# A change to a kernel

A Trainium2 kernel in Tile. Each change is traced through the code before it is run; then its result is given, and at the end why.

## The inputs

From the reference program:

~~~python
D_MODEL = 1024
BATCH = 1
SEQ = 256
DEPTH = 2
PLE_DIM = 256
D_FF = 2752
M_HEADS = 4
M_HEAD_DIM = 256
M_WIDTH = M_HEADS * M_HEAD_DIM
M_CHUNK = 64
CONV_K = 4
A_Q_HEADS = 16
A_KV_HEADS = 4
A_HEAD_DIM = 64
A_GROUP = A_Q_HEADS // A_KV_HEADS
A_WIDTH = A_Q_HEADS * A_HEAD_DIM
A_KV_WIDTH = A_KV_HEADS * A_HEAD_DIM
WINDOW = 128
A_BLOCK = 128
EPS = 1e-6
N_IN = 4 * M_WIDTH + 2 * M_HEADS + A_WIDTH + 2 * A_KV_WIDTH + 2 * D_MODEL
D_MIX = D_MODEL
A_DIM = D_MIX // 4
A_GROUPS = 4
A_CHUNK = 128
B_HEAD_DIM = 128
B_DIM = D_MIX // 2
B_HEADS = B_DIM // B_HEAD_DIM
B_CONV = 4
B_CHUNK = 64
C_HEAD_DIM = 64
C_DIM = D_MIX - A_DIM - B_DIM
C_HEADS = C_DIM // C_HEAD_DIM
C_CONFIGS = ((128, 1), (512, 4), (2048, 16))
C_QBLOCK = 128
ROPE_THETA = 10000.0
IN_SIZES = (A_DIM, A_DIM, 3 * B_DIM, B_DIM, B_HEADS, B_HEADS, C_DIM, C_DIM, C_DIM)
D_IN = sum(IN_SIZES)
D_FF_2 = ((8 * D_MODEL // 3 + 127) // 128) * 128
N_EXPERTS = 8
TOP_K = 2
N_DENSE = (DEPTH + 1) // 2
def setup_inputs(seed=0):
    out = dict(first_inputs(seed))
    for name, value in second_inputs(seed + 1).items():
        if name != "x":
            out[name + "_2"] = value
    return out
def setup_inputs(seed=0):
    import zlib
    import numpy as np
    out = dict(_drawn_inputs(seed))
    spreads = {}
    factors = {'ffn1_norm': 2.697,
     'm_conv_b': 8.0,
     'm_igate_b': 46.714,
     'm_out_norm': 3.387,
     'a_q_norm': 8.0,
     'a_k_norm': 6.312,
     'a_sinks': 31.293,
     'ple_norm': 4.234,
     'a_ln_g_2': 26.464,
     'a_ln_b_2': 25.271,
     'a_bs_2': 22.019,
     'b_norm_g_2': 7.558}
    for name, (base, spread) in spreads.items():
        noise = np.random.default_rng([zlib.crc32(name.encode()), seed]).standard_normal(out[name].shape)
        drawn = base * np.exp(spread * noise) if base else spread * noise
        out[name] = __import__('jax').numpy.asarray(drawn.astype(out[name].dtype))
    for name, factor in factors.items():
        out[name] = (out[name] * factor).astype(out[name].dtype)
    return out
~~~

## The kernel

This version passes the check below. Parts that the changes do not touch are left out, as marked.

~~~python
from contextlib import ExitStack
import ml_dtypes
import numpy as np
import concourse.bass as bass
import concourse.tile as tile
from concourse import mybir
F32 = mybir.dt.float32
F32R = mybir.dt.float32r
BF16 = mybir.dt.bfloat16
I32 = mybir.dt.int32
AF = mybir.ActivationFunctionType
ALU = mybir.AluOpType
AX = mybir.AxisListType
D = 1024
T = 256
KD = D // 128
DEPTH = 2
FF1 = 2752
FF2 = 2816
EPS = 1e-6
NPIECE = 39
NROW = 6
NRAW = 4
NSPLIT = 6
LAG = 2
MIX1 = "vtvtotot"
def n_tiles(n):
    out, c = [], 0
    while n - c >= 1024 or n - c in (512, 768):
        out.append((c, 512))
        c += 512
    r = n - c
    if r > 512:
        a = (r // 2 + 127) // 128 * 128
        out += [(c, a), (c + a, r - a)]
    elif r:
        out.append((c, r))
    return out
def k_tiles(k):
    return [(c, min(128, k - c)) for c in range(0, k, 128)]
def group(s):
    return 4 if s > 256 else 8
def lay_cols(w, tiles=None):
    k, n = w.shape
    parts = []
    for c, s in tiles or n_tiles(n):
        gr = group(s)
        for g in range(0, k // 128, gr):
            m = min(gr, k // 128 - g)
            b = w[g * 128:(g + m) * 128, c:c + s].reshape(m, 128, s)
            parts.append(b.transpose(1, 0, 2).reshape(-1))
    return np.concatenate(parts)
def lay_rows(w):
    k, n = w.shape
    parts = []
    kt = k_tiles(k)
    for i in range(0, len(kt), 2):
        pair = kt[i:i + 2]
        if len(pair) == 2 and pair[1][1] == 128:
            b = w[pair[0][0]:pair[0][0] + 256].reshape(2, 128, n).transpose(1, 0, 2)
            parts.append(b.reshape(-1))
        else:
            for c, s in pair:
                parts.append(w[c:c + s].reshape(-1))
    return np.concatenate(parts)
class FT:
    def __init__(self, K, name, wide=False):
        self.K, self.name, self.wide, self.p = K, name, wide, {}
    def piece(self, i, b, t):
        key = (i, b // 2) if self.wide else (i, b // 4, t)
        if key not in self.p:
            for j in range(2):
                self.p[(j,) + key[1:]] = self.K.piece([128, 2, T] if self.wide else [128, 4, 128], F32R, self.name)
        return self.p[key]
    def blocks(self, i, b, m, t, w=128):
        p = self.piece(i, b, t)
        if self.wide:
            return p[:w, b % 2:b % 2 + m, t * 128:(t + 1) * 128]
        return p[:w, b % 4:b % 4 + m]
    def per(self):
        return 2 if self.wide else 4
    def stat(self, b, t, w=128):
        return tuple(self.blocks(i, b, 1, t, w).rearrange("p k t -> p (k t)") for i in range(2))
    def mov(self, b):
        return tuple(self.piece(i, b, 0)[:, b % 2] for i in range(2))
class Kernel:
    def __init__(self, tc, A, ctx):
        self.tc, self.nc, self.A = tc, tc.nc, A
        nc = self.nc
        pool = lambda name, bufs=1, **k: ctx.enter_context(tc.tile_pool(name=name, bufs=bufs, **k))
        self.cst = pool("cst")
        self.wp = pool("wp")
        self.sm = pool("sm")
        self.act = pool("act")
        self.pm = pool("pm", space=bass.MemoryType.PSUM)
        self.h = self.cst.tile([128, 2, D], F32, name="h")
        self.clock, self.tasks, self.count, self.depth = 0.0, [], 0, 0
    def spawn(self, gen, delay=0.0):
        self.count += 1
        t = [self.clock + delay, self.count, gen, False]
        self.tasks.append(t)
        return t
    def advance(self, t):
        self.depth += 1
        try:
            t[0] = self.clock + next(t[2])
        except StopIteration:
            t[3] = True
            self.tasks.remove(t)
        self.depth -= 1
    def step(self):
        while True:
            ready = [t for t in self.tasks if t[0] <= self.clock]
            if not ready:
                return
            self.advance(min(ready, key=lambda t: t[1]))
    def join(self, *ts):
        while not all(t[3] for t in ts):
            self.step()
            rest = [t for t in ts if not t[3]]
            if rest:
                self.clock = max(self.clock, min(t[0] for t in self.tasks))
    def mm(self, out, lhsT, rhs, start=True, stop=True):
        n = 1
        for d in out.shape[1:]:
            n *= d
        self.clock += max(n, 256) / 2400.0 if lhsT.dtype == F32R else max(n, 128) / 600.0
        return self.nc.tensor.matmul(out, lhsT, rhs, start=start, stop=stop)
    def tr(self, out, src):
        self.clock += 0.11
        return self.nc.tensor.transpose(out, src, self.ident)
    def load_consts(self):
        nc = self.nc
        self.ident = self.const("c_ident", 128)
        self.mhalf = self.cst.tile([128, 32], F32, name="mhalf")
        nc.vector.memset(self.mhalf, -0.5)
        warm = self.small([128, 1], "warm")
        nc.scalar.activation(warm, self.mhalf[:, 0:1], AF.Tanh)
    def load_consts_1(self):
        nc = self.nc
        self.identb = self.cst.tile([128, 128], BF16, name="identb")
        nc.vector.tensor_copy(self.identb, self.ident)
        self.le = self.const("c_le", 128)
        self.gt = self.const("c_gt", 128)
        self.band = self.const("c_band", 256, BF16)
        self.neg = self.band[:, 128:]
        self.ones = self.cst.tile([128, 128], F32, name="ones")
        nc.vector.memset(self.ones, 1.0)
        self.kz = [self.cst.tile([128, 2, T], F32, name=f"kz{j}") for j in range(4)]
        for p in self.kz:
            for c in range(2):
                nc.gpsimd.memset(p[64 - 64 * c:128 - 64 * c, c], 0.0)
    def load_consts_2(self):
        self.cos = self.const("c_cos", 128).rearrange("p (t d) -> p t d", t=2)
        self.sin = self.const("c_sin", 128).rearrange("p (t d) -> p t d", t=2)
        self.dmask = self.const("c_dmask", 256, BF16)
        self.dnum = self.const("c_dnum", 256, BF16)
        self.lev = self.const("c_lev", 128, BF16)
        self.levT = self.const("c_levT", 7 * 128, BF16).rearrange("p (l s) -> p l s", s=128)
        self.iota = self.const("c_iota", 256)
        self.before = self.const("c_before", 64, BF16).rearrange("p (e j) -> p e j", j=8)
    def const(self, name, n, dt=F32):
        t = self.cst.tile([128, n], dt, name=name)
        self.nc.scalar.dma_start(t, self.A[name])
        return t
    def piece(self, shape, dt=F32, name="pc"):
        return self.act.tile(shape, dt, tag="pc", name=name, bufs=NPIECE)
    def row(self, shape):
        return self.act.tile(shape, F32, tag="row", name="row", bufs=NROW)
    def t1(self, shape, name="t1", dt=F32):
        return self.act.tile(shape, dt, tag="t1", name=name, bufs=6)
    def small(self, shape, tag, bufs=1, dt=F32):
        return self.sm.tile(shape, dt, tag=tag, name=tag, bufs=bufs)
    def ps(self):
        tag = "pw" if self.depth else "ps"
        return self.pm.tile([128, 512], F32, tag=tag, name=tag, bufs=4)
    def bcast_row(self, src, n, tag=None, eng=None):
        out = []
        for c in range(0, n, 512):
            m = min(512, n - c)
            t = self.row([128, m]) if tag is None else self.small([128, m], tag)
            (eng or self.nc.scalar).dma_start(t, bass.AP(tensor=src.tensor, offset=src.offset + c, ap=[[0, 128], [1, m]]))
            out.append(t)
        return out if tag is None else out[0]
    def chunk(self, src, off, p, m, s):
        nc = self.nc
        f = m * s
        raw = self.wp.tile([128, 2048], F32, tag="raw", name="raw", bufs=NRAW)
        nc.sync.dma_start(raw[:p, :f], bass.AP(tensor=src.tensor, offset=src.offset + off, ap=[[f, p], [1, f]]))
        out = []
        step = max(1, 1024 // s)
        for j in range(0, m, step):
            n = min(step, m - j)
            wh = self.wp.tile([128, 1024], F32R, tag="wh", name="wh", bufs=NSPLIT)
            wl = self.wp.tile([128, 1024], F32R, tag="wl", name="wl", bufs=NSPLIT)
            r = raw[:p, j * s:(j + n) * s]
            nc.scalar.activation(wh[:p, :n * s], r, AF.Copy)
            nc.vector.tensor_tensor(wl[:p, :n * s], r, wh[:p, :n * s].bitcast(F32), op=ALU.subtract)
            out += [(wh[:p, i * s:(i + 1) * s], wl[:p, i * s:(i + 1) * s]) for i in range(n)]
        return out
    def chunks_cols(self, src, off, k, tiles):
        for i, (c, s) in enumerate(tiles):
            gr = group(s)
            for g in range(0, k // 128, gr):
                m = min(gr, k // 128 - g)
                w = self.chunk(src, off, 128, m, s)
                off += 128 * m * s
                yield i, [(g + j,) + w[j] for j in range(m)]
    def chunks_rows(self, src, off, k, n):
        kt = k_tiles(k)
        for i in range(0, len(kt), 2):
            pair = kt[i:i + 2]
            if len(pair) == 2 and pair[1][1] == 128:
                w = self.chunk(src, off, 128, 2, n)
                off += 256 * n
                yield [(i + j, 128) + w[j] for j in range(2)]
            else:
                for j, (c, s) in enumerate(pair):
                    w = self.chunk(src, off, s, 1, n)
                    off += s * n
                    yield [(i + j, s) + w[0]]
    def mm3(self, ps, a, b, start, stop):
        self.mm(ps, a[0], b[0], start, False)
        self.mm(ps, a[0], b[1], False, False)
        self.mm(ps, a[1], b[0], False, stop)
    def rstd(self, out, var):
        n = 1
        for s in out.shape[1:]:
            n *= s
        e = self.mhalf[:, :n]
        if len(out.shape) == 3:
            e = e.rearrange("p (a b) -> p a b", b=out.shape[2])
        self.nc.gpsimd.tensor_tensor(out, var, e, op=ALU.pow)
    def split(self, dst, b0, m, t, ps, last=128):
        nc = self.nc
        b = b0
        while b < b0 + m:
            n = min(dst.per() - b % dst.per(), b0 + m - b)
            w = 128
            if last != 128 and b + n == b0 + m:
                if n > 1:
                    n -= 1
                else:
                    w = last
            hi, lo = dst.blocks(0, b, n, t, w), dst.blocks(1, b, n, t, w)
            p3 = ps[:w, (b - b0) * 128:(b - b0 + n) * 128].rearrange("p (k t) -> p k t", t=128)
            nc.scalar.activation(hi, p3, AF.Copy)
            nc.vector.tensor_tensor(lo, p3, hi.bitcast(F32), op=ALU.subtract)
            b += n
    def to_T(self, src, n, dst, b0, t, last=128):
        ps = self.ps()
        for j in range(n):
            w = last if j == n - 1 else 128
            self.tr(ps[:w, j * 128:(j + 1) * 128], src[:, j * 128:j * 128 + w])
        self.split(dst, b0, n, t, ps, last)
    def norm_prep(self, gain, wide=False, eng=None):
        nc = self.nc
        gb = self.bcast_row(gain, D, eng=eng)
        x = FT(self, "x", wide)
        def chain(t):
            ss = self.small([128, 2], "ss", 4)
            junk = self.piece([128, D], BF16, "junk")
            nc.scalar.activation(junk, self.h[:, t], AF.Square, accum_out=ss[:, 0:1])
            nc.vector.tensor_scalar(ss[:, 0:1], ss[:, 0:1], 1.0 / D, EPS, op0=ALU.mult, op1=ALU.add)
            self.rstd(ss[:, 1:2], ss[:, 0:1])
            xn = []
            for c in range(2):
                xn.append(self.piece([128, 512], F32, "xn"))
                nc.vector.scalar_tensor_tensor(xn[c], self.h[:, t, c * 512:(c + 1) * 512], ss[:, 1:2], gb[c], op0=ALU.mult, op1=ALU.mult)
            yield 1.5
            for c in range(2):
                self.to_T(xn[c], 4, x, 4 * c, t)
                yield 0.0
            yield 1.0
        return self.prep(x, chain)
    def raw_prep(self, wide=False):
        x = FT(self, "x", wide)
        def chain(t):
            yield 1.0
            for c in range(2):
                self.to_T(self.h[:, t, c * 512:(c + 1) * 512], 4, x, 4 * c, t)
                yield 0.0
            yield 1.0
        return self.prep(x, chain)
    def prep(self, x, chain):
        x.chain, x.task = chain, {}
        return x
    def go(self, x, t, delay=0.0):
        if x is not None:
            x.task[t] = self.spawn(x.chain(t), delay)
    def need(self, x, *ts):
        for t in ts:
            if t in getattr(x, "task", {}):
                self.join(x.task[t])
    def stream(self, chunks, n, use):
        pend = []
        for i, ch in enumerate(chunks):
            use(0, ch)
            self.step()
            pend.append(ch)
            while len(pend) > (LAG if i < LAG or i >= n - LAG else 1):
                use(1, pend.pop(0))
                self.step()
        for ch in pend:
            use(1, ch)
            self.step()
    def proj(self, x, src, off, k, tiles, evac):
        nk = k // 128
        ps = {}
        def use(t, c):
            i, ch = c
            s = tiles[i][1]
            self.need(x, t)
            if ch[0][0] == 0:
                ps[i, t] = self.ps()
            for kk, wh, wl in ch:
                self.mm3(ps[i, t][:, :s], x.stat(kk, t), (wh, wl), kk == 0, kk == nk - 1)
            if ch[-1][0] == nk - 1:
                evac(i, t, ps.pop((i, t))[:, :s])
        self.stream(self.chunks_cols(src, off, k, tiles), sum((nk + group(s) - 1) // group(s) for c, s in tiles), use)
    def proj_T(self, x, src, off, k, tiles, evac):
        self.need(x, 0, 1)
        for i, ch in self.chunks_cols(src, off, k, tiles):
            ps = self.ps()
            s = tiles[i][1]
            for c in range(0, s, 128):
                w = min(128, s - c)
                for kk, wh, wl in ch:
                    self.mm3(ps[:w, 2 * c:2 * c + T], (wh[:, c:c + w], wl[:, c:c + w]), x.mov(kk), kk == 0, kk == k // 128 - 1)
            evac(i, ps)
            self.step()
    def rows_proj(self, x, src, k, evac):
        nb = (k + 127) // 128
        ps = {}
        def use(t, ch):
            self.need(x, t)
            for kk, p, wh, wl in ch:
                if kk == 0:
                    ps[t] = [self.ps() for n in range(2)]
                if ("blk", kk, t) in getattr(x, "task", {}):
                    self.join(x.task["blk", kk, t])
                for n in range(2):
                    self.mm3(ps[t][n], x.stat(kk, t, p), (wh[:, n * 512:(n + 1) * 512], wl[:, n * 512:(n + 1) * 512]),
                             kk == 0, kk == nb - 1)
            if ch[-1][0] == nb - 1:
                evac(t, ps.pop(t))
        self.stream(self.chunks_rows(src, 0, k, D), (nb + 1) // 2 + (1 if k % 128 else 0), use)
    def ffn(self, x, gate, down, ff, evac_down):
        nc = self.nc
        tiles = n_tiles(ff)
# ... lines 351 to 353 left out
        def chain(g, n, b, t, last):
            yield 1.2
            self.to_T(g, n, hT, b, t, last=last)
            yield 1.0
# ... lines 358 to 374 left out
    def add_h(self, scale, nxt):
        def ev(t, ps):
            for n in range(2):
                hs = self.h[:, t, n * 512:(n + 1) * 512]
                self.nc.vector.scalar_tensor_tensor(hs, ps[n], scale, hs, op0=ALU.mult, op1=ALU.add)
            self.go(nxt, t, 1.0)
        return ev
    def conv_silu2(self, out, ps, w, b):
        nc = self.nc
        y = self.t1([128, T], "cy")
        if b is None:
            nc.scalar.activation(y, ps, AF.Copy, scale=w[:, 3:4])
        else:
            nc.scalar.activation(y, ps, AF.Identity, scale=w[:, 3:4], bias=b)
# ... lines 389 to 409 left out
    def row_scale(self, ss, shape, scale, eps, tag):
        r = self.small(shape, tag, 2)
        self.nc.vector.tensor_scalar(r, ss, scale, eps, op0=ALU.mult, op1=ALU.add)
        o = self.small(shape, tag + "o", 2)
        self.rstd(o, r)
        return o
    def swa(self, za, l, haT):
        nc, A, v = self.nc, self.A, self.nc.vector
# ... lines 418 to 422 left out
        def prep(t):
# ... lines 424 to 446 left out
            for j in range(4):
                for c in range(2):
                    p = slice(64 * c, 64 * c + 64)
                    nc.scalar.activation(kz[j][p, c, t * 128:(t + 1) * 128], ps[p, j * 128:(j + 1) * 128], AF.Copy, scale=gq[p, 1:2])
            for b in range(0, 8, 4):
                ps = self.ps()
# ... lines 453 to 456 left out
                for j in (0, 2):
# ... lines 458 to 460 left out
                    nc.scalar.activation(aqT[g][:, :, t * 128:(t + 1) * 128],
                                         ps[:, j * 128:(j + 2) * 128].rearrange("p (j t) -> p j t", t=128), AF.Copy, scale=gq[:, 0:1])
            yield 4.0
        pT = {}
        def unit(t, kv, u, last):
# ... lines 466 to 480 left out
            v.tensor_scalar(nm, mx, -1.0, None, op0=ALU.mult)
            v.tensor_tensor(es, sinks[:, h0:h0 + nh], mx, op=ALU.subtract)
            for j in range(nh):
                nc.scalar.activation(s[:, j], p3[:, j], AF.Exp, bias=nm[:, j:j + 1], scale=0.125, accum_out=den[:, j:j + 1])
# ... lines 485 to 503 left out
        def lane(i):
            for n, un in enumerate(units):
                if n % 2 == i:
                    yield from unit(*un)
# ... lines 508 to 512 left out
        def whole():
            ts = [self.spawn(prep(t)) for t in range(2)]
            while not all(t[3] for t in ts):
                yield 0.5
            ts = [self.spawn(lane(i), 1.5 * i) for i in range(2)]
            while not all(t[3] for t in ts):
                yield 0.5
        return whole()
    def trans_p(self, s, nh, t, pt, u):
        ps = self.ps()
        for b in range(t + 1):
            for j in range(nh):
                self.tr(ps[:, (b * nh + j) * 128:(b * nh + j + 1) * 128], s[:, j, b * 128:(b + 1) * 128])
        for b in range(t + 1):
            self.nc.scalar.activation(pt[b][:, u:u + nh], ps[:, b * nh * 128:(b + 1) * nh * 128].rearrange("p (j t) -> p j t", t=128), AF.Copy)
    def mlstm_decay(self, za, l, P, m):
        nc, A, v = self.nc, self.A, self.nc.vector
# ... lines 530 to 537 left out
        v.tensor_scalar(x, x, 0.0, None, op0=ALU.min)
        v.tensor_tensor(g[:, :, 4:8], x3, sp.rearrange("p (t h) -> p t h", h=4), op=ALU.subtract)
        G = [self.piece([128, 4, 128], F32, "G") for t in range(2)]
        for t in range(2):
# ... lines 542 to 552 left out
        for t in range(2):
            c = slice(4 * t, 4 * t + 4)
            p = [self.piece([128, 4, 128], F32, "mP") for _ in range(t + 1)]
            P.append(p)
            v.tensor_copy(m[:, 0, c], Fp[:, c])
            d = [self.ps() for _ in range(t + 1)]
# ... lines 559 to 572 left out
    def mlstm(self, qT, kT, vt, P, m, so, t, hmT):
# ... lines 574 to 586 left out
        for b in range(t + 1):
# ... lines 588 to 590 left out
            s = self.piece([128, 4, 128], F32, "sT")
            nc.scalar.activation(s, ps.rearrange("p (h k) -> p h k", k=128), AF.Copy)
            sT.append(s)
        if t:
            v.tensor_tensor(den, den, d2, op=ALU.add)
# ... lines 596 to 600 left out
        for h0 in range(0, 4, 2):
            num = self.ps()
            nums.append(num)
            for j in range(2):
                h = h0 + j
# ... lines 606 to 623 left out
    def hybrid_mix(self, l, x, nxt):
        nc, A = self.nc, self.A
        w = A["w_in"][l]
        off = 0
        P2 = lambda n: [[self.piece([128, 512], F32, n) for _ in range(2)] for _ in range(2)]
        tiles = [(0, 392), (392, 384), (776, 384), (1160, 384)]
# ... lines 630 to 632 left out
        def ev(i, t, ps):
            za[t][i] = self.piece([128, tiles[i][1]], F32, "za")
            nc.scalar.activation(za[t][i], ps, AF.Copy)
        self.proj(x, w, off, D, tiles, ev)
        off += D * 1544
# ... lines 638 to 647 left out
        def ev_qk(c, ps):
            qk[c // 2] = self.piece([128, 2, T], F32, "qk")
            for j in range(2):
                self.conv_silu2(qk[c // 2][:, j], ps[:, j * T:(j + 1) * T], cw[:, c + j], cw[:, c + j, 4:5])
        def ev_v(i, t, ps):
            vt[t][i] = self.piece([128, 512], F32, "vt")
            nc.scalar.activation(vt[t][i], ps, AF.Copy)
        def ev_o(i, t, ps):
            o = tho[t][i] = self.piece([128, 512], F32, "tho")
            nc.scalar.activation(o, ps, AF.Tanh, scale=0.5)
            nc.vector.scalar_tensor_tensor(o, o, 1.0, gn[i], op0=ALU.add, op1=ALU.mult)
# ... lines 659 to 671 left out
        def ev(i, t, ps):
            gates[t][i] = self.piece([128, 512], F32, "gate")
            nc.scalar.activation(gates[t][i], ps, AF.Tanh, scale=0.5)
        self.proj(x, w, off, D, t512 * 2, ev)
        self.join(swa)
        def ev(i, t, ps):
            o = gates[t][i]
            nc.vector.scalar_tensor_tensor(o, o, 1.0, ps, op0=ALU.add, op1=ALU.mult)
# ... lines 680 to 682 left out
        def chain(o, i, t):
            yield 1.5
            self.to_T(o, 4, mT, 4 * i, t)
            yield 1.0
        def ev(i, t, ps):
            o, u = gates[t][i], gates[t][2 + i]
            nc.vector.scalar_tensor_tensor(u, u, 1.0, ps, op0=ALU.add, op1=ALU.mult)
            nc.vector.tensor_tensor(o, o, u, op=ALU.add)
            task = self.spawn(chain(o, i, t))
            for j in range(4):
                mT.task["blk", 4 * i + j, t] = task
# ... lines 694 to 696 left out
    def ple(self, l, x, nxt):
        nc, A = self.nc, self.A
# ... lines 699 to 701 left out
        hi, lo = pT.piece(0, 0, 0), pT.piece(1, 0, 0)
        nc.scalar.activation(hi, pr, AF.Copy)
        nc.vector.tensor_tensor(lo, pr, hi.bitcast(F32), op=ALU.subtract)
        pp = [[None] * 2 for _ in range(2)]
        def ev(i, t, ps):
            pp[t][i] = self.piece([128, 512], F32, "pp")
            nc.scalar.activation(pp[t][i], ps, AF.Copy)
        self.proj(pT, A["ple_proj_w"][l], 0, 256, [(0, 512), (512, 512)], ev)
        def ev(t, ps):
            for n in range(2):
                h = self.h[:, t, n * 512:(n + 1) * 512]
                th = self.piece([128, 512], F32, "th")
                nc.scalar.activation(th, ps[n], AF.Tanh, scale=0.5)
                nc.vector.scalar_tensor_tensor(th, th, 1.0, pp[t][n], op0=ALU.add, op1=ALU.mult)
                nc.vector.scalar_tensor_tensor(h, th, 0.5, h, op0=ALU.mult, op1=ALU.add)
            self.go(nxt, t, 2.5)
# ... lines 718 to 746 left out
    def dilated(self, zc, yT, y0):
# ... lines 748 to 751 left out
        for t in range(2):
            parts = [(zc[t][0][:, 8:264], 0), (zc[t][0][:, 264:388], 256), (zc[t][1][:, :132], 380)]
            z = self.piece([128, 8, 64], F32, "rz")
            zf = z.rearrange("p h d -> p (h d)")
            zs.append(zf)
            for p, c in parts:
                nc.scalar.activation(zf[:, c:c + p.shape[-1]], p, AF.Copy)
            r = self.piece([128, 8, 64], F32, "rp")
            for c in range(2):
# ... lines 761 to 765 left out
        for t in range(2):
# ... lines 767 to 770 left out
            p3 = ps.rearrange("p (j t) -> p j t", t=128)
            nc.scalar.activation(qT[:, :, t * 128:(t + 1) * 128], p3[:, :2], AF.Copy)
            for j in range(2):
                for c in range(2):
                    p = slice(64 * c, 64 * c + 64)
                    nc.scalar.activation(kz[j][p, c, t * 128:(t + 1) * 128], p3[p, 2 + j], AF.Copy)
            yield 1.5
        def unit(t, u, pt):
# ... lines 779 to 800 left out
        def out(t, pt):
            o = self.ps()
            for j in range(2):
                for c in range(2):
                    h = 2 * j + c
                    for b in range(t + 1):
                        self.mm(o[64 * c:64 * c + 64, j * 128:(j + 1) * 128],
                                zc[b][1][:, 132 + 64 * h:132 + 64 * (h + 1)], pt[b][:, h], b == 0, b == t)
            self.split(yT, y0, 2, t, o)
        def one(t):
            pt = [self.piece([128, 4, 128], F32, "cpT") for _ in range(t + 1)]
            ts = [self.spawn(unit(t, u, pt), 1.0 * u) for u in range(0, 4, 4 // (t + 1))]
            while not all(x[3] for x in ts):
                yield 0.3
            out(t, pt)
            yield 1.0
        yield from one(0)
        yield from one(1)
    def delta_gates(self, zc, l, be, E):
        nc, A, v = self.nc, self.A, self.nc.vector
# ... lines 821 to 827 left out
        v.tensor_scalar(be, be, 0.5, 0.5, op0=ALU.mult, op1=ALU.add)
# ... lines 829 to 832 left out
        G = [self.piece([128, 4, 128], F32, "dG") for _ in range(2)]
# ... lines 834 to 852 left out
    def delta(self, kqv, be, E, gates, ys):
# ... lines 854 to 861 left out
        def scales(i, o):
            sqs = []
            for g in range(2):
                sqs.append(self.piece([128, 2, T], F32, "dsq"))
                nc.scalar.activation(sqs[-1], kqv[2 * i + g], AF.Square)
            yield 2.0
# ... lines 868 to 876 left out
        v.tensor_tensor(bk, be, kap, op=ALU.mult)
# ... lines 878 to 883 left out
        def m_part(t, b):
            e = E[t] if b == t else E[2]
            ps = self.ps()
            for h in range(4):
                mm(hs(ps, h), k(h, t), k(h, b))
            M = Ms[t, b] = pc("dM")
            for h in range(4):
                v.scalar_tensor_tensor(M[:, h], hs(ps, h), row[:, t, h:h + 1], e[:, h], op0=ALU.mult, op1=ALU.mult)
        def inverse(t):
            b4 = lambda a: a[:, None, :].to_broadcast([128, 4, 128])
            M = Ms[t, t]
# ... lines 895 to 898 left out
            v.tensor_tensor(r, blk(ps), b4(self.levT[:, 0]), op=ALU.mult)
            v.tensor_tensor(r, b4(self.ident), r, op=ALU.subtract)
            yield 1.6
            for l in range(1, 7):
# ... lines 903 to 910 left out
                for h in range(4):
                    mm(hs(ps, h), tT[:, h], y[:, h])
                v.tensor_tensor(r, r, blk(ps), op=ALU.subtract)
                yield 0.9
        def a_part():
# ... lines 916 to 943 left out
        for t, b in order:
            m_part(t, b)
            yield 0.0
            if b == t:
                ts.append(self.spawn(inverse(t), 2.0))
        ts.append(self.spawn(a_part(), 1.0))
        while not all(t[3] for t in ts):
            yield 0.3
        w = []
        for t in range(2):
            vb = As["v", t]
            if t:
                ps = self.ps()
                for h in range(4):
                    mm(hs(ps, h), As["m"][:, h], w[0][:, h])
                v.tensor_tensor(vb, vb, blk(ps), op=ALU.subtract)
                yield 1.0
            ps = self.ps()
            for h in range(4):
                mm(hs(ps, h), R[t][:, h], vb[:, h])
            wt = pc("dw")
            nc.scalar.activation(wt, blk(ps), AF.Copy)
            w.append(wt)
            yield 0.8
            def out(t):
# ... lines 969 to 985 left out
    def trans4(self, a, o):
        ps = self.ps()
        for h in range(4):
            self.tr(ps[:, h * 128:(h + 1) * 128], a[:, h])
        self.nc.scalar.activation(o, ps.rearrange("p (h s) -> p h s", s=128), AF.Copy)
        return o
    def add_ln(self, g, b, nxt, out=None):
        nc, v = self.nc, self.nc.vector
        alpha = (2.0 * DEPTH) ** 0.25
        gb, bb = self.bcast_row(g, D), self.bcast_row(b, D)
        def ev(t, ps, sums=None):
            h = self.h[:, t]
            st = self.small([128, 6], "lst", 2)
            if sums is None:
                sums = st[:, 0:2]
                for n in range(2):
                    c = slice(n * 512, (n + 1) * 512)
                    v.scalar_tensor_tensor(h[:, c], h[:, c], alpha, ps[n], op0=ALU.mult, op1=ALU.add, accum_out=sums[:, n:n + 1])
            v.tensor_tensor(st[:, 2:3], sums[:, 0:1], sums[:, 1:2], op=ALU.add)
            v.tensor_scalar(st[:, 2:3], st[:, 2:3], -1.0 / D, None, op0=ALU.mult)
            junk = self.piece([128, D], BF16, "junk")
            nc.scalar.activation(junk, h, AF.Square, bias=st[:, 2:3], accum_out=st[:, 3:4])
            v.tensor_scalar(st[:, 4:5], st[:, 3:4], 1.0 / D, 1e-5, op0=ALU.mult, op1=ALU.add)
            self.rstd(st[:, 5:6], st[:, 4:5])
            for n in range(2):
                c = slice(n * 512, (n + 1) * 512)
                v.scalar_tensor_tensor(h[:, c], h[:, c], st[:, 2:3], gb[n], op0=ALU.add, op1=ALU.mult)
            for n in range(2):
                c = slice(n * 512, (n + 1) * 512)
                v.scalar_tensor_tensor(h[:, c], h[:, c], st[:, 5:6], bb[n], op0=ALU.mult, op1=ALU.add)
                if out is not None:
                    nc.sync.dma_start(out[:, t, c], h[:, c])
            self.go(nxt, t, 1.0)
        return ev
    def mix2(self, l, x, nxt):
        nc, A, v = self.nc, self.A, self.nc.vector
        w = A["w_in_2"][l]
        off = 0
        cw = self.small([128, 12, 4], "cw2")
        nc.scalar.dma_start(cw, A["conv_2"][l])
        zc = [[None] * 2 for _ in range(2)]
        def ev(i, t, ps):
            zc[t][i] = self.piece([128, 388], F32, "zc")
            nc.scalar.activation(zc[t][i], ps, AF.Copy)
        self.proj(x, w, off, D, [(0, 388), (388, 388)], ev)
        off += D * 776
        be, E, yT = self.small([128, 2, 4], "dbe"), [None] * 3, FT(self, "yT")
        gates = self.spawn(self.delta_gates(zc, l, be, E), 0.5)
        dil = self.spawn(self.dilated(zc, yT, 0), 1.0)
        kqv = {}
        def ev_T(c, ps):
            kqv[c // 2] = self.piece([128, 2, T], F32, "kqv")
            for j in range(2):
                self.conv_silu2(kqv[c // 2][:, j], ps[:, j * T:(j + 1) * T], cw[:, c + j], None)
            if c % 4 == 2:
                kqv["kqv"[c // 4]] = True
        def part(i):
            self.proj_T(x, w, off, D, [(0, 256), (256, 256)], lambda c, ps: ev_T(4 * i + 2 * c, ps))
        ys = [None, None]
        part(0)
        off += D * 512
        delta = self.spawn(self.delta(kqv, be, E, gates, ys), 2.0)
        K = {"ln_g": self.bcast_row(A["a_ln_g_2"][l], 256, "alg"), "ln_b": self.bcast_row(A["a_ln_b_2"][l], 256, "alb")}
        K["ws"] = self.row([128, 4, 128])
        nc.scalar.dma_start(K["ws"], A["a_ws_2"][l])
        nc.gpsimd.tensor_tensor(K["ws"], K["ws"], self.le[:, None, :].to_broadcast([128, 4, 128]), op=ALU.mult)
        K["bs"] = self.small([128, 4], "abs")
        nc.scalar.dma_start(K["bs"], A["a_bs_2"][l])
        gm = []
        def ev(i, t, ps):
            gm.append(self.spawn(self.gmlp(ps, t, K, yT, 2)))
        self.proj(x, w, off, D, [(0, 512)], ev)
        off += D * 512
        part(1)
        off += D * 512
        ng = self.bcast_row(A["b_norm_g_2"][l], 128, "dng")
        v.tensor_scalar(ng, ng, 0.5, None, op0=ALU.mult)
        zs = [None, None]
        def ev(i, t, ps):
            z = zs[t] = self.piece([128, 512], F32, "zs")
            z3 = z.rearrange("p (h d) -> p h d", d=128)
            nc.scalar.activation(z, ps, AF.Tanh, scale=0.5)
            v.scalar_tensor_tensor(z, z, 1.0, ps, op0=ALU.add, op1=ALU.mult)
            v.tensor_tensor(z3, z3, ng[:, None, :].to_broadcast([128, 4, 128]), op=ALU.mult)
        self.proj(x, w, off, D, [(0, 512)], ev)
        off += D * 512
        part(2)
        yT.task = {}
        def fin(t):
            while ys[t] is None:
                yield 0.3
            z3 = zs[t].rearrange("p (h d) -> p h d", d=128)
            yield 3.0
            v.tensor_tensor(z3, z3, ys[t], op=ALU.mult)
            yield 0.8
            self.to_T(zs[t], 4, yT, 4, t)
            yield 1.0
        fs = [self.spawn(fin(t)) for t in range(2)]
        for t in range(2):
            for b in range(8):
                yT.task["blk", b, t] = [dil, dil, gm[t], gm[t]][b] if b < 4 else fs[t]
        self.rows_proj(yT, A["w_out_2"][l], D, self.add_ln(A["ln1_g_2"][l], A["ln1_b_2"][l], nxt))
    def moe(self, x):
        nc, A, v = self.nc, self.A, self.nc.vector
        rw = self.t1([128, KD, 8], "rw")
        nc.scalar.dma_start(rw, A["moe_router_2"])
        rh = [self.t1([128, KD, 8], n, F32R) for n in ("rh", "rl")]
        v.tensor_copy(rh[0], rw)
        v.tensor_tensor(rh[1], rw, rh[0].bitcast(F32), op=ALU.subtract)
        rt = self.small([128, 3, 2, 8], "rt")
        sel, pos, cmb = [rt[:, i] for i in range(3)]
        over = self.small([128, 1], "rover", dt=I32)
        xt = [[[None] * 2 for t in range(2)] for i in range(2)]
        def tokens(t):
            while not x.task[t][3]:
                yield 0.5
            for c in range(2):
                for i in range(2):
                    xt[i][t][c] = self.piece([128, 512], F32R, "xt")
                h = self.h[:, t, c * 512:(c + 1) * 512]
                nc.scalar.activation(xt[0][t][c], h, AF.Copy)
                v.tensor_tensor(xt[1][t][c], h, xt[0][t][c].bitcast(F32), op=ALU.subtract)
                nc.scalar.activation(h, h, AF.Copy, scale=(2.0 * DEPTH) ** 0.25)
        def router():
            while not (x.task[0][3] and x.task[1][3]):
                yield 0.5
            ps = self.ps()
            for k in range(KD):
                self.mm3(ps[:8, :T], (rh[0][:, k], rh[1][:, k]), x.mov(k), k == 0, k == KD - 1)
            lT = self.t1([8, T], "lT")
            nc.scalar.activation(lT, ps[:8, :T], AF.Copy)
            yield 0.5
            ps = self.ps()
            for t in range(2):
                nc.tensor.transpose(ps[:, 8 * t:8 * t + 8], lT[:, t * 128:(t + 1) * 128], self.ident[:8, :8])
            yield 0.5
            self.route(ps[:, :16].rearrange("p (t e) -> p t e", e=8), sel, cmb)
            yield 2.5
            ps = self.ps()
            mm = self.mm
            mm(ps[:, 0:8], self.le, sel[:, 0])
            mm(ps[:, 8:16], self.ones, sel[:, 0], True, False)
            mm(ps[:, 8:16], self.le, sel[:, 1], False, True)
            mm(ps[:, 16:24], self.ones, sel[:, 0], True, False)
            mm(ps[:, 16:24], self.ones, sel[:, 1], False, True)
            v.tensor_tensor(pos, ps[:, 0:16].rearrange("p (t e) -> p t e", e=8), sel, op=ALU.mult)
            v.tensor_scalar(pos, pos, -1.0, None, op0=ALU.add)
            top = self.small([128, 2], "rtop")
            v.tensor_reduce(top[:, 0:1], ps[:, 16:24], AX.X, ALU.max)
            v.tensor_scalar(top[:, 0:1], top[:, 0:1], -128.0, 0.0, op0=ALU.add, op1=ALU.max)
            v.tensor_copy(over, top[:, 0:1])
            yield 1.0
        routed = self.spawn(router())
        for t in range(2):
            self.spawn(tokens(t))
        g = [None] * 2
        def ev(i, t, ps):
            if i == 0:
                g[t] = self.piece([128, 512], F32, "ga")
                nc.scalar.activation(g[t], ps, AF.Silu)
            else:
                v.tensor_tensor(g[t], g[t], ps, op=ALU.mult)
        self.proj(x, A["moe_gu_2"], 0, D, n_tiles(FF2)[:1] * 2, ev)
        self.join(routed)
        sums = self.small([128, 2, 2], "sums")
        self.experts(xt, pos, cmb, 0, sums, g)
        n = nc.values_load(over[0:1, 0:1], min_val=0, max_val=128)
        with self.tc.If(n > 0):
            self.experts(xt, pos, cmb, 128, sums)
        return sums
    def route(self, ps, sel, cmb):
        nc, v = self.nc, self.nc.vector
        lg = self.small([128, 2, 8], "lg")
        c = self.small([128, 2, 2, 8, 8], "rc")
        st = self.small([128, 4], "rst")
        full = [128, 2, 8, 8]
        v.tensor_copy(lg, ps)
        this, other = lg[:, :, :, None].to_broadcast(full), lg[:, :, None, :].to_broadcast(full)
        v.tensor_reduce(st[:, 0:2], lg, AX.X, ALU.max)
        v.tensor_scalar(st[:, 0:2], st[:, 0:2], -1.0, None, op0=ALU.mult)
        v.tensor_tensor(c[:, 0], other, this, op=ALU.is_gt)
        v.tensor_tensor(c[:, 1], other, this, op=ALU.is_equal)
        for t in range(2):
            nc.scalar.activation(lg[:, t], lg[:, t], AF.Exp, bias=st[:, t:t + 1])
        v.tensor_tensor(c[:, 1], c[:, 1], self.before[:, None].to_broadcast(full), op=ALU.mult)
        v.tensor_tensor(c[:, 0], c[:, 0], c[:, 1], op=ALU.add)
        v.tensor_reduce(sel, c[:, 0], AX.X, ALU.add)
        v.tensor_scalar(sel, sel, 1.5, None, op0=ALU.is_lt)
        v.tensor_tensor(cmb, lg, sel, op=ALU.mult)
        v.tensor_reduce(st[:, 2:4], cmb, AX.X, ALU.add)
        v.reciprocal(st[:, 2:4], st[:, 2:4])
        v.tensor_tensor(cmb, cmb, st[:, 2:4, None].to_broadcast([128, 2, 8]), op=ALU.mult)
    def gather(self, xt, pos, cmb, e0, first, out, g=None):
# ... lines 1179 to 1181 left out
        for t in range(2):
            for j in range(2):
                v.tensor_scalar(s[:, t, j], self.iota[:, first:first + 128], pos[:, t, e0 + j:e0 + j + 1], None, op0=ALU.is_equal)
        nc.scalar.activation(sr, s, AF.Copy)
        yield 1.5
        if g:
# ... lines 1188 to 1192 left out
            p3 = ps.rearrange("p (b s) -> p b s", s=128)
            nc.scalar.activation(hh[0], p3, AF.Copy)
            v.tensor_tensor(hh[1], p3, hh[0].bitcast(F32), op=ALU.subtract)
            out.append(hh)
        xe = FT(self, "xe", wide=True)
        for k in range(0, KD, 2):
            for i in range(2):
                ps = self.ps()
                for kk in range(2):
                    f = (k + kk) * 128
                    for t in range(2):
                        self.mm(ps[:, kk * T:(kk + 1) * T], xt[i][t][f // 512][:, f % 512:f % 512 + 128],
                                sr[:, t].rearrange("p j s -> p (j s)"), t == 0, t == 1)
                nc.scalar.activation(xe.piece(i, k, 0), ps.rearrange("p (k s) -> p k s", k=2), AF.Copy)
            yield 0.0 if g else 3.0
        ps = self.ps()
# ... lines 1209 to 1211 left out
        sT = self.piece([128, 2, 2, 128], F32R, "ST")
        nc.scalar.activation(sT, ps.rearrange("p (j t s) -> p j t s", j=2, t=2), AF.Copy)
        ps = self.ps()
        cm = self.small([128, 2], "cm", 2)
# ... lines 1216 to 1221 left out
    def experts(self, xt, pos, cmb, first, sums, g=None):
        nc, A, v = self.nc, self.A, self.nc.vector
        tiles = n_tiles(FF2)
# ... lines 1225 to 1228 left out
        def back(e, down, sT, cm):
            j = e % 2
            yh = []
            for c in range(2):
                yh.append([self.piece([128, 512], F32R, "yh") for _ in range(2)])
                nc.scalar.activation(yh[c][0], down[c], AF.Copy, scale=cm[:, j:j + 1])
                v.scalar_tensor_tensor(yh[c][1], down[c], cm[:, j:j + 1], yh[c][0].bitcast(F32), op0=ALU.mult, op1=ALU.subtract)
            yield 2.0
            for t in range(2):
# ... lines 1238 to 1247 left out
        def turn(g, nb, hh):
            yield 1.2
            ps = self.ps()
            for b in range(nb):
                self.tr(ps[:, b * 128:(b + 1) * 128], g[:, b * 128:(b + 1) * 128])
            hh += [self.piece([128, 4, 128], F32R, "hh") for _ in range(2)]
            p3 = ps[:, :nb * 128].rearrange("p (b s) -> p b s", s=128)
            nc.scalar.activation(hh[0][:, :nb], p3, AF.Copy)
            v.tensor_tensor(hh[1][:, :nb], p3, hh[0][:, :nb].bitcast(F32), op=ALU.subtract)
            yield 1.0
        def up(x, n, j, gen):
            s = tiles[n][1]
            g = self.piece([128, 512], F32, "ga")
            for m in range(2):
                ps = self.ps()
                for _ in range(KD // group(s)):
                    i, ch = next(gen)
                    for kk, wh, wl in ch:
                        self.mm3(ps[:, :s], x.stat(kk, j), (wh, wl), kk == 0, kk == KD - 1)
                    self.step()
                if m == 0:
# ... lines 1269 to 1273 left out
        def dn(n, hT, task, down, gen):
            for _ in range(tiles[n][1] // 256):
                for kk, p, wh, wl in next(gen):
                    self.join(task)
                    if kk == 0:
                        down.extend(self.ps() for _ in range(2))
                    b = kk - tiles[n][0] // 128
                    for c in range(2):
                        self.mm3(down[c], (hT[0][:, b], hT[1][:, b]), (wh[:, c * 512:(c + 1) * 512], wl[:, c * 512:(c + 1) * 512]),
                                 kk == 0, kk == FF2 // 128 - 1)
                self.step()
        prev, last = None, None
        for e in range(8):
# ... lines 1287 to 1291 left out
            n0 = 1 if g and e == 0 else 0
            gen_gu = self.chunks_cols(A["moe_gu_2"], e * size_gu + n0 * 2 * D * tiles[0][1], D, [x for x in tiles[n0:] for _ in range(2)])
            gen_dn = self.chunks_rows(A["moe_dn_2"], e * size_dn, FF2, D)
            for n in range(nt):
# ... lines 1296 to 1307 left out
    def run(self, x, out):
        nc, A = self.nc, self.A
        rows = lambda a: a.rearrange("(t p) d -> p t d", p=128)
        nc.sync.dma_start(self.h[:, 0], rows(x)[:, 0])
        self.load_consts()
        y = self.norm_prep(A["ffn1_norm"][0], eng=nc.sync)
        self.go(y, 0)
        self.need(y, 0)
        def second(x):
            nc.sync.dma_start(self.h[:, 1], rows(x)[:, 1])
            self.load_consts_1()
            yield from y.chain(1)
        y.task[1] = self.spawn(second(x), 1.0)
        x = y
        for l in range(DEPTH):
            nxt = self.norm_prep(A["mix_norm"][l], wide=True)
            self.ffn(x, A["ffn1_gu"][l], A["ffn1_dn"][l], FF1, self.add_h(0.5, nxt))
# ... lines 1325 to 1329 left out
            self.ffn(x, A["ffn2_gu"][l], A["ffn2_dn"][l], FF1, self.add_h(0.5, nxt))
            x, nxt = nxt, self.norm_prep(A["ffn1_norm"][l + 1]) if l + 1 < DEPTH else self.raw_prep(wide=True)
            self.ple(l, x, nxt)
            x = nxt
        for l in range(DEPTH):
            nxt = self.raw_prep(wide=l % 2 == 1)
            self.mix2(l, x, nxt)
# ... lines 1337 to 1347 left out
NEG = -1.0e30
def consts():
# ... lines 1350 to 1355 left out
    for l in range(7):
        b = 1 << l
        lev.append((i[:, None] // (2 * b) == i[None, :] // (2 * b)) & (i[:, None] // b % 2 == 1) & (i[None, :] // b % 2 == 0))
    lev = [m.astype(np.float32) for m in lev]
    off = 128 + i[:, None] - np.arange(256)[None, :]
# ... lines 1361 to 1366 left out
    return {
# ... lines 1368 to 1373 left out
        "c_iota": np.tile(np.arange(256, dtype=np.float32), (128, 1)),
        "c_before": half(np.tile((np.arange(8)[None, :] < np.arange(8)[:, None]).astype(np.float32).reshape(-1), (128, 1))),
# ... lines 1376 to 1418 left out
def lay_pairs(a, b, tiles):
    return np.concatenate([lay_cols(m, [t]) for t in tiles for m in (a, b)])
def lay_moe(I):
    return {
        "moe_router_2": I["moe_router_2"][0].reshape(KD, 128, 8).transpose(1, 0, 2).copy(),
        "moe_gu_2": np.concatenate([lay_pairs(a, b, n_tiles(FF2)) for a, b in zip(I["moe_w_gate_2"][0], I["moe_w_up_2"][0])]),
        "moe_dn_2": np.concatenate([lay_rows(w) for w in I["moe_w_down_2"][0]]),
    }
def layout(I):
    I = {k: np.asarray(v) for k, v in I.items()}
# ... lines 1429 to 1442 left out
def kernel(**inputs):
# ... lines 1444 to 1446 left out
    arrays, A = {}, {}
    for name, a in layout(inputs).items():
        name_d = f"in_{name}_dram"
        arrays[name_d] = np.ascontiguousarray(a)
        A[name] = nc.dram_tensor(name_d, a.shape, mybir.dt.from_np(a.dtype), kind="ExternalInput").ap()
    out = nc.dram_tensor("out_0_dram", (T, D), F32, kind="ExternalOutput").ap()
    with tile.TileContext(nc) as tc, ExitStack() as ctx:
        Kernel(tc, A, ctx).run(A["x"], out)
    r = run_bass_kernel_spmd(nc, [arrays], core_ids=[0])
    return r.results[0]["out_0_dram"].reshape(1, T, D)
~~~

## The check

Each version is built for the chip and then run in the instruction-level simulator with its race detector on. The run must end, and the outputs must be finite and agree with the reference within bounds. A version can fail by a data race, a semaphore race, a deadlock, NaN or inf, wrong values, a read of memory that it has not written, or a refusal by the build. The simulator fills memory that was never written with NaN and refuses most reads of bytes that still belong to an earlier tile. Tile gives a tile its slot at its first write; tiles of one tag take their slots in the order in which the code first writes them, while other ready work may be reordered; a deadlock over slots is found when the kernel is built. The race detector takes semaphore waits and drains, with what follows from them, as order. Queue order serves between TensorE's matmuls and transposes, except in the row-tile case below; on another engine it does not order a compute instruction's write after an earlier compute instruction's read, whatever the distance. It also counts as data races, when nothing orders them, two engines on one PSUM bank and 32-partition quadrant, reads included; two matmuls from different row tiles of one tiling mode into one bank and quadrant; and two Pool instructions in which different Q7 cores both read or both write the same 16 partitions, the cores being counted from each operand's start partition. A wait on an engine's compute instruction covers its earlier compute instructions. Most reads of SBUF or PSUM bytes last written under another tensor's name are refused, padding included.

## Change 1, to the kernel above

~~~diff
--- before.py
+++ after.py
@@ -95,6 +95,7 @@
         self.pm = pool("pm", space=bass.MemoryType.PSUM)
         self.h = self.cst.tile([128, 2, D], F32, name="h")
         self.clock, self.tasks, self.count, self.depth = 0.0, [], 0, 0
+        self.early = {}
     def spawn(self, gen, delay=0.0):
         self.count += 1
         t = [self.clock + delay, self.count, gen, False]
@@ -185,9 +186,17 @@
     def chunk(self, src, off, p, m, s):
         nc = self.nc
         f = m * s
+        out = []
+        for q in self.early.pop((src.tensor.name, src.offset + off), []):
+            wh = self.wp.tile([128, 1024], F32R, tag="wh", name="wh", bufs=NSPLIT)[:, :512]
+            wl = self.wp.tile([128, 1024], F32R, tag="wl", name="wl", bufs=NSPLIT)[:, :512]
+            nc.scalar.activation(wh, q, AF.Copy)
+            nc.vector.tensor_tensor(wl, q, wh.bitcast(F32), op=ALU.subtract)
+            out += [(wh, wl)]
+        if out:
+            return out
         raw = self.wp.tile([128, 2048], F32, tag="raw", name="raw", bufs=NRAW)
         nc.sync.dma_start(raw[:p, :f], bass.AP(tensor=src.tensor, offset=src.offset + off, ap=[[f, p], [1, f]]))
-        out = []
         step = max(1, 1024 // s)
         for j in range(0, m, step):
             n = min(step, m - j)
@@ -198,6 +207,11 @@
             nc.vector.tensor_tensor(wl[:p, :n * s], r, wh[:p, :n * s].bitcast(F32), op=ALU.subtract)
             out += [(wh[:p, i * s:(i + 1) * s], wl[:p, i * s:(i + 1) * s]) for i in range(n)]
         return out
+    def ahead(self, src, off):
+        q = self.early[src.tensor.name, src.offset + off] = []
+        for j in range(4):
+            q.append(self.piece([128, 512], F32, "early"))
+            self.nc.sync.dma_start(q[j], bass.AP(tensor=src.tensor, offset=src.offset + off + j * 512, ap=[[2048, 128], [1, 512]]))
     def chunks_cols(self, src, off, k, tiles):
         for i, (c, s) in enumerate(tiles):
             gr = group(s)
@@ -1084,6 +1098,9 @@
         for t in range(2):
             for b in range(8):
                 yT.task["blk", b, t] = [dil, dil, gm[t], gm[t]][b] if b < 4 else fs[t]
+        if l == DEPTH - 1:
+            for i in range(3):
+                self.ahead(A["moe_gu_2"], i * 262144)
         self.rows_proj(yT, A["w_out_2"][l], D, self.add_ln(A["ln1_g_2"][l], A["ln1_b_2"][l], nxt))
     def moe(self, x):
         nc, A, v = self.nc, self.A, self.nc.vector
~~~

### Trace

1. The diff, hunk by hunk.
 - `__init__`: adds a Python dict `self.early`; no memory.
 - `chunk`, top: pops a list keyed by tensor name and element offset. For each entry it makes one `wh` and one `wl` tile (tags `wh`, `wl`, `bufs=NSPLIT` = 6), uses columns 0..511, writes `wh` on ScalarE and `wl` on VectorE, and returns without a `raw` tile.
 - `out = []` moves up.
 - `ahead`: four `pc` pieces `[128, 512]` F32 per chunk, each filled by a DMA on the sync queue.
 - `mix2`: in the last layer, three `ahead` calls (offsets 0, 262144, 524288 of `moe_gu_2`) before `rows_proj`. That makes 12 `pc` tiles.

2. Are the preloaded bytes the right ones? `lay_cols` with s = 512 gives `group(512)` = 4, and a block is transposed to [128, 4, 512]. A partition's stride is therefore 2048 elements, block j starts at j*512, and a chunk is 128*2048 = 262144 elements. `ahead` reads offset + j*512 with `[[2048, 128], [1, 512]]`, which is block j of that layout. The chunk offsets in `moe`'s `proj` over `n_tiles(FF2)[:1] * 2` are 0, 262144, 524288 and 786432, so the first three keys match and the fourth misses and takes the old path. The values close as correct.

3. Could a key be hit by the wrong caller? The name is `in_moe_gu_2_dram`. In `experts`, the printed offset is `e * size_gu + n0 * 2 * D * tiles[0][1]`; for e = 0 with `g`, n0 = 1, which starts at 1048576, past all three keys. Other weights have other names. `pop` also empties the entry. This closes.

4. Operand legality. `q` is an F32 SBUF tile written whole by its DMA, and `wh` is F32R in SBUF as before. `wl` reads `q` and `wh.bitcast(F32)`, both [128, 512], starting at partition 0. Columns 512..1023 of the new tiles are never written, and the returned tuples cover only `[:, :512]`, so nothing reads them. In `proj`, each `(kk, wh, wl)` has 512 columns to match `ps[i, t][:, :s]`. This closes.

5. How many `wh` slots does one chunk take now? Old path: `step = max(1, 1024 // 512)` = 2, with m = 4, so j = 0 and 2, giving two tiles of 1024 columns. New path: one tile per block, four tiles. The unused half of each tile does not shrink the slot. A chunk doubles from 2 slots to 4.

6. How many chunks live at once in `stream`? In this `proj`, n = 2 + 2 = 4. With LAG = 2, the limit is 2 for i < 2 and also for i >= 2, so it is 2 on every trip.
 - i = 0: c0 made, `use(0, c0)`; pend = [c0].
 - i = 1: c1 made, `use(0, c1)`; pend = [c0, c1], and 2 > 2 is false.
 - i = 2: c2 made, `use(0, c2)`; pend has 3, so `use(1, c0)` runs now.
 - i = 3: c3 made by the old path, `use(0, c3)`, then `use(1, c1)`.
 - The tail: `use(1, c2)` and `use(1, c3)`.
 Old demand before the first `use(1, c0)`: 3 chunks * 2 = 6, which is exactly NSPLIT. New demand: 3 * 4 = 12 against 6.

7. Number the `wh` tiles: c0 has W1..W4, c1 has W5..W8, c2 has W9..W12. Even with all six slots free at the start, W1..W6 fill them, and W7 (block 2 of c1) must reuse W1's slot or that of another c0 tile. Each of W1..W4 is read by `use(0, c0)` and again by `use(1, c0)`: `self.mm3(ps[i, t][:, :s], x.stat(kk, t), (wh, wl), ...)`. A c0 tile is therefore not released before the token-tile-1 matmuls of c0. W5 and W6 are also held, by `use(1, c1)`, which is later still.

8. Can the scheduler bring `use(1, c0)` forward, ahead of the writing of W7? Its inputs are c0's tiles (written), `x.stat(kk, 1)`, and the PSUM tile `ps[0, 1]`. Other ready work may be reordered, so this is the line that could rescue it. The PSUM tile comes from `self.ps()` at depth 0, tag `ps`, made in `if ch[0][0] == 0:`. Follow that tag:
 - `use(0, c0)`: tile 0, first block 0, makes and first writes `ps[0, 0]`.
 - `use(0, c1)`: first block 4, makes none.
 - `use(0, c2)`: tile index 1, first block 0, makes and first writes `ps[1, 0]`.
 - `use(1, c0)`: makes and first writes `ps[0, 1]`.
 Within tag `ps`, `ps[0, 1]` is first written after `ps[1, 0]`, although four bufs exist. The first write of `ps[1, 0]` reads W9.

9. Close the ring. W9 is first written after W7 and W8, because one tag's tiles are first written in code order. W7 waits for a c0 slot. The c0 slot waits for `use(1, c0)`, which writes `ps[0, 1]`. `ps[0, 1]` follows `ps[1, 0]`, which needs W9. No printed line breaks this ring: `self.step()` between the uses advances generators, and those draw the `pw` tag and do not read c0. The `wl` tag has the same counts. The ring depends on counts alone, not on timing or on how many slots earlier phases still hold.

10. The `pc` tag: 12 pieces of 39 are taken from the end of `mix2` until c0..c2 are split. During that span `junk` in `add_ln`, the pieces of `x`, `yT`, the `xt` pieces and the `ga` pieces also draw on it. Each early piece is released by its two reads, but those reads for c1 block 2 wait inside the ring of step 9. The total cannot be formed, since `delta`, `dilated` and `gmlp` are partly left out. At worst it adds a second slot wait of the same kind.

11. Races around the new accesses: the DMA into a `pc` slot and the ScalarE and VectorE reads of `q` are tile accesses, so Tile derives the waits. The Trainium skill's page on DMA requires a wait on the completion semaphore before dependent data is used, and that edge is generated here. No new PSUM access appears. This closes.

12. Weighing: the data, keys and operands hold. What is met first, and on every schedule, is the slot cycle: 12 tiles wanted of a 6-slot tag before the first release, with the `ps` tag's order preventing the release from coming early. The forecast is that the build finds a deadlock over slots in the MoE's first projection.

Verdict before the run: it deadlocks (chance of passing: 4 in 100).

### Result

The version deadlocked.

~~~text
DeadlockException: Deadlock detected!
Tile raw_17124 (needed by I-17125, InstDMACopy from kernel.py::199) is waiting for a slot of tag 'raw' (without tag= or offset=, a tile's tag is its name) of pool 'wp' (bufs=4); all of that tag's slots are held by raw_16888, raw_17056, raw_17078, raw_17102.
Tile wh_16748 (needed by I-16750, InstActivation from kernel.py::193) is waiting for a slot of tag 'wh' (without tag= or offset=, a tile's tag is its name) of pool 'wp' (bufs=6); all of that tag's slots are held by wh_16701, wh_16705, wh_16709, wh_16713, wh_16740, wh_16744.
If the tiles on a line above must be live at the same time, raise bufs= for their tag or give some of them another tag.
  line 1470, in kernel: with tile.TileContext(nc) as tc, ExitStack() as ctx:
~~~

## Trying a fix

Steps 5 to 9 found it. `wh_16748` is W7 of step 7; the six `wh` holders, 16701 to 16744, are W1 to W6. The `raw` line follows from the blocked splits. Packing two early blocks per 1024-column pair restores two slots per chunk, within NSPLIT.

~~~diff
--- before.py
+++ after.py
@@ -188,10 +188,13 @@
         f = m * s
         out = []
-        for q in self.early.pop((src.tensor.name, src.offset + off), []):
-            wh = self.wp.tile([128, 1024], F32R, tag="wh", name="wh", bufs=NSPLIT)[:, :512]
-            wl = self.wp.tile([128, 1024], F32R, tag="wl", name="wl", bufs=NSPLIT)[:, :512]
-            nc.scalar.activation(wh, q, AF.Copy)
-            nc.vector.tensor_tensor(wl, q, wh.bitcast(F32), op=ALU.subtract)
-            out += [(wh, wl)]
+        early = self.early.pop((src.tensor.name, src.offset + off), [])
+        for j in range(0, len(early), 2):
+            wh = self.wp.tile([128, 1024], F32R, tag="wh", name="wh", bufs=NSPLIT)
+            wl = self.wp.tile([128, 1024], F32R, tag="wl", name="wl", bufs=NSPLIT)
+            for i, q in enumerate(early[j:j + 2]):
+                c = slice(i * 512, (i + 1) * 512)
+                nc.scalar.activation(wh[:, c], q, AF.Copy)
+                nc.vector.tensor_tensor(wl[:, c], q, wh[:, c].bitcast(F32), op=ALU.subtract)
+                out += [(wh[:, c], wl[:, c])]
         if out:
             return out
~~~

Chunks c0, c1 and c2 now take 2 + 2 + 2 = 6 slots of `wh` and of `wl`, as before the change, so `use(1, c0)` can release the first pair. The two halves are disjoint and both are written before use. The remaining risk is the `pc` tag, where 12 early pieces stay live through `rows_proj`; the message names no waiting `pc` tile although scheduling reached the MoE projection, so a pass is likely. Chance of passing: 90 in 100.

The patched version passed the check.

The run confirms that two early blocks per tile remove the deadlock in this check, and that the 12 early `pc` pieces also fit; it gives no spare-slot count, and the patched version was not run on a chip. The patch cures the fault and gives up no part of the change: `ahead`, its three offsets and its place before `rows_proj` stay. Speed was not timed.

## Why change 1 failed

The rule that decides the case comes from the check: tiles of one tag are first written in code order, and a slot is free only after the last use of its tile. Before the change, `step = max(1, 1024 // s)` put two 512-column blocks in one tile, so the three chunks that `stream` builds before `use(1, c0)` fitted `NSPLIT = 6` exactly, with no slot to spare.

On a chip. The build stops while the instructions are being ordered, so no program exists and nothing reaches a chip.

The trace in hindsight. Steps 5 to 9 decided it: the count of tiles per chunk, the chunks built before the first release, and the `ps` order that keeps `use(1, c0)` from running early. Step 10 rested on left-out lines and left its total open; the message names no `pc` tile, and the patched version passes with the 12 pieces in place. The trace did not foresee the `raw` line. Step 9's remark on the `wl` counts holds, although the message lists no `wl` tile: the seventh `wl` tile is computed from the seventh `wh` tile, which is still waiting. The layout and key checks in steps 2 and 3 fit the patched version, which keeps `ahead` and the same three offsets.

To carry over. When a change makes more tiles of an existing tag per trip of a loop, count the tiles that the code writes before the first release, compare with `bufs`, and check whether another tag's first-write order keeps the releasing work from moving earlier.
